# A change to a kernel

A Trainium2 kernel in raw Bass. Each change is traced through the code before it is run; then its result is given, and at the end why.

## The inputs

From the reference program:

~~~python
D_MODEL = 1024
BATCH = 1
SEQ = 2048
DEPTH = 1
D_MIX = D_MODEL
D_RET = D_MIX // 2
D_POOL = D_MIX - D_RET
RET_HEADS = 8
RET_HEAD_DIM = D_RET // RET_HEADS
RET_CHUNK = 128
ROPE_BASE = 10000.0
POOL_WINDOWS = (2, 4, 8, 16)
POOL_GROUPS = len(POOL_WINDOWS)
POOL_GROUP_DIM = D_POOL // POOL_GROUPS
D_IN_PROJ = 4 * D_RET + D_POOL
N_EXPERTS = 32
TOP_K = 4
D_EXPERT = D_MODEL
SWIGLU_LIMIT = 7.0
SWIGLU_ALPHA = 1.702
PLE_DIM = 256
NORM_EPS = 1e-5
GN_EPS = 1e-5
D_MIX_2 = D_MODEL
ATTN_WIDTH = D_MIX_2 // 2
SSM_WIDTH = D_MIX_2 - ATTN_WIDTH
QK_NOPE_DIM = 128
QK_ROPE_DIM = 64
V_HEAD_DIM = 128
N_ATTN_HEADS = ATTN_WIDTH // V_HEAD_DIM
Q_RANK = D_MODEL // 4
KV_RANK = D_MODEL // 8
ROPE_THETA = 10000.0
Q_BLOCK = 128
SSM_GROUP_CH = 16
SSM_GROUPS = SSM_WIDTH // SSM_GROUP_CH
SSM_STATE = 64
DT_MIN = 1e-3
DT_MAX = 1e-1
EPS = 1e-6
SPLITS = (Q_RANK, KV_RANK, QK_ROPE_DIM, ATTN_WIDTH, SSM_WIDTH, SSM_WIDTH)
D_IN = sum(SPLITS)
_drawn_inputs = setup_inputs
def setup_inputs(seed=0):
    out = dict(first_inputs(seed))
    for name, value in second_inputs(seed + 1).items():
        if name != "x":
            out[name + "_2"] = value
    return out
def setup_inputs(seed=0):
    import zlib
    import numpy as np
    out = dict(_drawn_inputs(seed))
    spreads = {}
    factors = {'expert_b_gate_up': 4.244,
     'expert_b_down': 3.424,
     'norm_ple_w': 37.163,
     's5_lam_re_2': 200.0,
     'b_glu_2': 8.0,
     's5_lam_im_2': 30.176,
     's5_log_dt_2': 31.552,
     's5_b_re_2': 41.736,
     's5_b_im_2': 42.016,
     's5_c_re_2': 41.368,
     's5_c_im_2': 41.968}
    for name, (base, spread) in spreads.items():
        noise = np.random.default_rng([zlib.crc32(name.encode()), seed]).standard_normal(out[name].shape)
        drawn = base * np.exp(spread * noise) if base else spread * noise
        out[name] = __import__('jax').numpy.asarray(drawn.astype(out[name].dtype))
    for name, factor in factors.items():
        out[name] = (out[name] * factor).astype(out[name].dtype)
    return out
~~~

## The kernel

This version passes the check below. Parts that the changes do not touch are left out, as marked.

~~~python
from contextlib import ExitStack
import math
import numpy as np
import concourse.bass as bass
from concourse import mybir
F32 = mybir.dt.float32
I32 = mybir.dt.int32
U32 = mybir.dt.uint32
ALU = mybir.AluOpType
ACT = mybir.ActivationFunctionType
AX = mybir.AxisListType.X
P = 128
SEQ, D = 2048, 1024
# ... lines 14 to 16 left out
D_RET, HEADS, HD = 512, 8, 64
# ... lines 18 to 30 left out
E, TOPK, CAP = 32, 4, SEQ
# ... lines 32 to 35 left out
class Chain:
    def __init__(self, eng, sem):
        self.eng, self.sem, self.base, self.n = eng, sem, 0, 0
    def start(self, base):
        self.base, self.n = base, 0
    def link(self, ins):
        self.n += 1
        ins.then_inc(self.sem, 1)
        self.eng.wait_ge(self.sem, self.base + self.n)
# ... lines 45 to 67 left out
def make_identity(pool, ch, ident, done):
    ch.link(pool.memset(ident, 0.0))
    pool.affine_select(out=ident, in_=ident, compare_op=ALU.not_equal, fill=1.0, base=0,
                       pattern=[[-1, P]], channel_multiplier=1).then_inc(done, 1)
def mixer_phase(nc, I, S):
    with ExitStack() as ctx:
        sb = lambda name, shape, dt=F32: ctx.enter_context(nc.sbuf_tensor(name, shape, dt))
        pb = lambda name, w: ctx.enter_context(nc.psum_tensor(name, [P, w], F32))
# ... lines 76 to 84 left out
        ident = sb("ident", [P, P])
# ... lines 86 to 88 left out
        before = sb("before", [P, P])
# ... lines 90 to 166 left out
        names = [f"w_in_rows{k}" for k in range(KD)] + """loads weights w_in_scaled pool_chain dve_setup act_setup pool_setup tables_in sines
            x_loaded xT_ps xT_sb sumsq1 rstd1_ready proj_ps proj_sb rope_done qk_ps qkT_sb qx_sb sc_ps kv_ps
            sT_sb state_new y_ps pl_ps pl_sb mx_ps mx_sb tanh_done ret_done ret_ps ret_sb o_ps h_half h_done sumsq2
            hn_done hn_ps hn_sb_done lg_ps mask_done ex_done rank_ps pos_done h_stored hn_stored
            dve_chain list_zeroed y_zeroed slots_seen totals_ps ends_ready """.split()
# ... lines 172 to 222 left out
        def _(pool):
            ch = Chain(pool, s["pool_chain"])
# ... lines 225 to 227 left out
            ch.link(pool.memset(ident[:, :], 0.0))
            ch.link(pool.affine_select(out=ident[:, :], in_=ident[:, :], compare_op=ALU.not_equal, fill=1.0, base=0,
# ... lines 230 to 237 left out
            for h in range(HEADS):
                half = slice(HD * (h % 2), HD * (h % 2) + HD)
# ... lines 240 to 259 left out
        def _(act):
# ... lines 261 to 267 left out
            def evacuate(t, par, n, has_prev):
# ... lines 269 to 273 left out
                if n < 2:
                    dst = qk[:, n * HEADS:(n + 1) * HEADS, :, :].rearrange("p h two f -> p (h two f)")
                else:
                    dst = vgu[:, par, (n - 2) * BANK:(n - 1) * BANK]
                act.activation(dst, PJ[n % 2][:, :], ACT.Copy, scale=rstd1[:, :]).then_inc(s["proj_sb"], 1)
# ... lines 279 to 282 left out
            def body(t, par, has_prev, has_next):
# ... lines 284 to 309 left out
                for n, done in enumerate(("h_half", "h_done")):
                    cols = slice(n * BANK, (n + 1) * BANK)
# ... lines 312 to 332 left out
            for h in range(HEADS):
                half = slice(HD * (h % 2), HD * (h % 2) + HD)
# ... lines 335 to 350 left out
        def _(dve):
            ch = Chain(dve, s["dve_chain"])
# ... lines 353 to 361 left out
            for g, w in enumerate(WINDOWS):
# ... lines 363 to 365 left out
                ch.link(dve.scalar_tensor_tensor(band[:, g, :], inside[:, :], 1.0 / w, ident[:, :],
# ... lines 367 to 370 left out
                ch.link(dve.tensor_tensor(band0[:, g, :], recip0[:, :], ident[:, :], ALU.subtract))
# ... lines 372 to 381 left out
            def inv_rms(src, ms, y, t_, eps, count):
                ch.link(dve.tensor_scalar(ms[:, :], src[:, :], 1.0 / count, eps, ALU.mult, ALU.add))
# ... lines 384 to 406 left out
            def body(t, par, has_prev, has_next):
# ... lines 408 to 430 left out
                dve.wait_ge(s["y_ps"], t + 1)
# ... lines 432 to 452 left out
                for n, done in enumerate(("h_half", "h_done")):
                    cols = slice(n * BANK, (n + 1) * BANK)
# ... lines 455 to 545 left out
        def _(pe):
            pe.wait_ge(s["pool_setup"], 2)
            def transpose_x(t, par, has_prev):
# ... lines 549 to 551 left out
                for k in range(KD):
                    mm = pe.transpose(TR[:, k * P:(k + 1) * P], x_sb[:, par, k * P:(k + 1) * P], ident[:, :])
# ... lines 554 to 563 left out
            def project_out(n, steps):
                for k in steps:
# ... lines 566 to 572 left out
            def body(t, par, has_prev, has_next):
# ... lines 574 to 580 left out
                for j in range(2 * PAIRS):
                    src = rot[:, 2 * j:2 * j + 2, :, :].rearrange("p h two f -> p (h two f)")
                    mm = pe.transpose(SC[:, j * P:(j + 1) * P], src, ident[:, :])
# ... lines 584 to 589 left out
                for h in range(HEADS):
                    half = slice(HD * (h % 2), HD * (h % 2) + HD)
# ... lines 592 to 604 left out
                for g in range(GROUPS):
                    ug = slice(2 * BANK + g * P, 2 * BANK + (g + 1) * P)
# ... lines 607 to 620 left out
                mm.then_inc(s["y_ps"], 1)
# ... lines 622 to 632 left out
                for a in range(PAIRS):
                    mm = pe.transpose(KV[:, a * P:(a + 1) * P], ret[:, 2 * a:2 * a + 2, :].rearrange("p h e -> p (h e)"), ident[:, :])
# ... lines 635 to 642 left out
                for k in range(KD):
                    mm = pe.transpose(SC[:, k * P:(k + 1) * P], hn_sb[:, k * P:(k + 1) * P], ident[:, :])
# ... lines 645 to 675 left out
A_PARTS = (slice(0, 4), slice(4, 6), slice(6, 8))
# ... lines 677 to 682 left out
        mm = pe.matmul(out, short(k), w_low(k), start=False, stop=(k == last))
    return mm
def expert_phase(nc, I, S):
    with ExitStack() as ctx:
        sb = lambda name, shape, dt=F32: ctx.enter_context(nc.sbuf_tensor(name, shape, dt))
        pb = lambda name, w: ctx.enter_context(nc.psum_tensor(name, [P, w], F32))
# ... lines 689 to 694 left out
        ident = sb("ident2", [P, P])
# ... lines 696 to 712 left out
        names = """ident_ready bf_zeroed rows_free ids_free ids_seen xT_ps x_hi_ready x_ready bg_in0 bg_in1 bg_in2
            bg_in3 bd_in hi_done lo_done gu_ps gu_taken gate_ready tanh_ready acted_ready aT_ps a_hi_ready a_ready y_ps y_taken
            y_stored y_seen dve_chain pool_chain""".split()
# ... lines 716 to 724 left out
        def read(eng, table, i, most):
            return eng.value_load(S[table][0:1, bass.ds(i, 1)], min_val=0, max_val=most)
        def experts(eng, first, mid, last):
            def mids(i):
                start, n = read(eng, "starts", i, MAX_TILES - 2), read(eng, "n_mid", i, most_mid)
                with eng.Fori(0, n) as t:
                    mid(i, t, eng.snap(start + t + 1, min_val=0, max_val=MAX_TILES - 1))
            def change(i):
                start, n = read(eng, "starts", i, MAX_TILES - 2), read(eng, "n_mid", i, most_mid)
                last(i, eng.snap(start + n + 1, min_val=0, max_val=MAX_TILES - 1), i + 1)
                first(i + 1, read(eng, "starts", i + 1, MAX_TILES - 2))
            n_long = read(eng, "n_long", 0, E - 2)
            first(0, 0)
            with eng.Fori(0, n_long) as i:
                mids(i)
                change(i)
            with eng.Fori(n_long, E - 1) as i:
                change(i)
            mids(E - 1)
            start, n = read(eng, "starts", E - 1, MAX_TILES - 2), read(eng, "n_mid", E - 1, most_mid)
            last(E - 1, eng.snap(start + n + 1, min_val=0, max_val=MAX_TILES - 1), None)
        def place(m):
            c, k0, k1 = UNITS[m]
            return c, slice(k0, k1), stage[:, m % STAGES, 0:k1 - k0, :]
# ... lines 749 to 768 left out
        def _(pool):
            ch = Chain(pool, s["pool_chain"])
            make_identity(pool, ch, ident[:, :], s["ident_ready"])
# ... lines 772 to 796 left out
        def _(act):
            def bias(i, c):
                e = read(act, "order", i, E - 1)
                cols = slice(c * BANK, (c + 1) * BANK)
# ... lines 801 to 810 left out
            def tanh_of(g, c, n=P):
                act.wait_ge(s["gate_ready"], g * GU_CHUNKS + (c + 1))
                if c == 0:
                    act.wait_ge(s["y_stored"], g * 16 + 16)
# ... lines 815 to 826 left out
            def store(i, g, more, n):
                row = nc.s_assert_within(act.snap(read(act, "rows64", i, Y_ROWS // HALF) * HALF + more), 0, Y_ROWS - P,
                                         skip_runtime_bounds_check_because="the tables' rows end at Y_ROWS")
                act.wait_ge(s["y_taken"], g + 2)
                act.dma_start(S["y"][bass.ds(row, n)], y_sb[0:n, :]).then_inc(s["y_stored"], 16)
# ... lines 832 to 901 left out
            act.sem_inc(s["y_stored"], 16)
# ... lines 903 to 912 left out
            act.wait_ge(s["y_stored"], total * 16 + 16)
            act.sem_inc(s["y_seen"], 1)
        @block.vector
        def _(dve):
            ch = Chain(dve, s["dve_chain"])
# ... lines 918 to 932 left out
            def gates(e, g, c, n=P):
# ... lines 934 to 939 left out
                cols = slice(c * BANK, (c + 1) * BANK)
# ... lines 941 to 952 left out
            def take_y(e, g, n=P):
                assert ch.n == (3 * GU_CHUNKS if n == P else EXPERT_LINKS - 1), ch.n
                if n == P:
                    dve.sem_inc(s["dve_chain"], EXPERT_LINKS - ch.n)
                dve.wait_ge(s["bd_in"], e * 16 + 16)
                dve.wait_ge(s["y_ps"], g + 1)
# ... lines 959 to 1043 left out
        def _(pe):
            def transpose_rows(g):
                pe.wait_ge(s["rows_in"], g * 16 + 16)
                for k in range(KD):
                    mm = pe.transpose(TX[:, k * P:(k + 1) * P], rows[:, k * P:(k + 1) * P], ident[:, :])
                mm.then_inc(s["xT_ps"], 1)
            def transpose_act(g, n):
                pe.wait_ge(s["acted_ready"], g * GU_CHUNKS + (2, 3, 4)[n])
                for k in range(A_PARTS[n].start, A_PARTS[n].stop):
                    mm = pe.transpose(TA[:, k % 4 * P:(k % 4 + 1) * P], acted[:, k * P:(k + 1) * P], ident[:, :])
# ... lines 1054 to 1065 left out
            def tile(i, g, n=P, new=False):
# ... lines 1067 to 1097 left out
                down(1, 2).then_inc(s["y_ps"], 1)
# ... lines 1099 to 1116 left out
def combine_phase(nc, I, S):
    with ExitStack() as ctx:
        sb = lambda name, shape, dt=F32: ctx.enter_context(nc.sbuf_tensor(name, shape, dt))
        pb = lambda name, w: ctx.enter_context(nc.psum_tensor(name, [P, w], F32))
# ... lines 1121 to 1128 left out
        ident = sb("ident3", [P, P])
        slots = [sb(f"slots{u}", [P, TOPK], I32) for u in range(2)]
        y_rows = sb("y_rows", [P, TOPK, D])
# ... lines 1132 to 1144 left out
        G = pb("G3", 2 * BANK)
        PP = pb("PP3", 2 * BANK)
        Z = [pb("Z0", BANK), pb("Z1", BANK)]
        names = """gains gate_in ple_in proj_in0 proj_in1 ident_ready gate_scaled proj_hi proj_lo y_seen y_used h_loaded h2_done hT_ps hT_sb pT_ps
            pT_sb sumsq_h rstd_h_ready g_ps tanh_done pp_ps h3_done sumsq_3 x2_done sumsq_2 rstd_2_ready x2T_ps x2_hi_ready x2T_sb
            z_ps z_sb x2_stored z_stored dve_chain pool_chain""".split()
# ... lines 1151 to 1198 left out
        def _(pool):
            ch = Chain(pool, s["pool_chain"])
            make_identity(pool, ch, ident[:, :], s["ident_ready"])
            def gather(t, par, has_prev):
# ... lines 1203 to 1207 left out
                for k in range(TOPK):
                    pool.indirect_dma_start(y_rows[:, k, :], None, S["y"], bass.IndirectOffsetOnAxis(
# ... lines 1210 to 1220 left out
        def _(act):
# ... lines 1222 to 1237 left out
            def gate(t):
                act.wait_ge(s["g_ps"], t + 1)
                act.wait_ge(s["rstd_h_ready"], t + 1)
                act.activation(tanh[:, 0:BANK], G[:, 0:BANK], ACT.Tanh, scale=rstd_h[:, :])
                act.activation(tanh[:, BANK:], G[:, BANK:], ACT.Tanh, scale=rstd_h[:, :]).then_inc(s["tanh_done"], 1)
# ... lines 1243 to 1290 left out
        def _(dve):
            ch = Chain(dve, s["dve_chain"])
# ... lines 1293 to 1298 left out
            def combine(t, par):
                dve.wait_ge(s["y_in"], t * (16 * TOPK) + 16 * TOPK)
                dve.wait_ge(s["h_loaded"], t * 32 + 32)
                for k in range(TOPK):
                    last = dve.scalar_tensor_tensor(h[:, par, :], y_rows[:, k, :], S["gates"][:, bass.ds(t * TOPK + k, 1)],
# ... lines 1304 to 1357 left out
        def _(pe):
            pe.wait_ge(s["ident_ready"], 1)
            def body(t, par, has_prev, has_next):
                if has_next:
# ... lines 1362 to 1364 left out
                    for k in range(KD):
                        mm = pe.transpose(TR[:, k * P:(k + 1) * P], h[:, par, k * P:(k + 1) * P], ident[:, :])
# ... lines 1367 to 1369 left out
                    for k in range(PLE // P):
                        mm = pe.transpose(PP[:, k * P:(k + 1) * P], p_sb[:, par, k * P:(k + 1) * P], ident[:, :])
# ... lines 1372 to 1377 left out
                    for n in range(2):
                        for k in range(KD):
                            mm = pe.matmul(G[:, n * BANK:(n + 1) * BANK], hT[:, k, :], w_gate[:, k, n * BANK:(n + 1) * BANK],
                                           start=(k == 0), stop=(k == KD - 1))
                    mm.then_inc(s["g_ps"], 1)
                if not is_step(t, 0):
                    pe.wait_ge(s["x2_done"], t)
                    for k in range(KD):
                        mm = pe.transpose(TR[:, k * P:(k + 1) * P], h[:, 1 - par, k * P:(k + 1) * P], ident[:, :])
# ... lines 1387 to 1415 left out
Z_ATTN = Z_GA
QUADS = TILES // 4
RANK = KV_RANK
def attention_phase(nc, I, S):
    with ExitStack() as ctx:
        sb = lambda name, shape, dt=F32: ctx.enter_context(nc.sbuf_tensor(name, shape, dt))
        pb = lambda name, w: ctx.enter_context(nc.psum_tensor(name, [P, w], F32))
# ... lines 1423 to 1430 left out
        ident = sb("ident4", [P, P])
# ... lines 1432 to 1468 left out
        names = """gains w_q_in w_kv_in positions z_in0 z_in1 z_in2 z_in3 ident_ready freq_ready bf_zeroed w_ready wT_ps wT_sb abs_ps abs_sb
            angles_ready sines sumsq kr2_ready scaled zT_ps zT_act zT_dve
            qn_ps qn_hi_ready qn_ready qr_ps qr2_ready qrT_ps qr_hi_ready qr_ready sc_ps max_done exp_done
            pt_ps pt_act pt_dve oT_ps oT_sb o_ps o_done o_seen o_stored dve_chain pool_chain""".split()
# ... lines 1473 to 1480 left out
        def _(sp):
# ... lines 1482 to 1486 left out
            for g in range(QUADS):
                src = S["z"][g * BANK:(g + 1) * BANK, 0:Z_ATTN].rearrange("(t p) d -> p t d", p=P)
                sp.dma_start(z_in[:, 4 * g:4 * g + 4, :], src).then_inc(z_ins[g], 16)
# ... lines 1490 to 1499 left out
        def _(pool):
            ch = Chain(pool, s["pool_chain"])
            make_identity(pool, ch, ident[:, :], s["ident_ready"])
# ... lines 1503 to 1509 left out
        def _(act):
# ... lines 1511 to 1524 left out
            for g in range(QUADS):
                cols = slice(g * BANK, (g + 1) * BANK)
                for i, dst in enumerate((kr_hi[:, cols], c_hi[:, cols], zqT[:, 0, cols], zqT[:, 1, cols])):
                    act.wait_ge(s["zT_ps"], 4 * g + i + 1)
                    act.activation(dst, SC[:, i * BANK:(i + 1) * BANK], ACT.Copy).then_inc(s["zT_act"], 1)
# ... lines 1530 to 1570 left out
        def _(dve):
            ch = Chain(dve, s["dve_chain"])
# ... lines 1573 to 1607 left out
            for g in range(QUADS):
                cols = slice(g * BANK, (g + 1) * BANK)
# ... lines 1610 to 1667 left out
        def _(pe):
            pe.wait_ge(s["ident_ready"], 1)
            pe.wait_ge(s["w_ready"], 1)
            for k in range(2):
                for h in range(A_HEADS):
                    n = k * A_HEADS + h
                    pe.transpose(SC[:, n * P:(n + 1) * P], w_uq[:, k, h, 0:NOPE], ident[:, :])
            for h in range(A_HEADS):
                mm = pe.transpose(SC[:, 2 * BANK + h * P:2 * BANK + (h + 1) * P], w_ukv[:, h, 0:NOPE], ident[:, :])
# ... lines 1677 to 1683 left out
            for g in range(QUADS):
                for i in range(4):
# ... lines 1686 to 1691 left out
                    for j in range(4):
                        t = 4 * g + j
                        src = (kr2[:, t, :, :].rearrange("p two d -> p (two d)"), c_rows(t), z_in[:, t, 0:P], z_in[:, t, P:2 * P])[i]
                        mm = pe.transpose(SC[:, i * BANK + j * P:i * BANK + (j + 1) * P], src, ident[:, :])
                    mm.then_inc(s["zT_ps"], 1)
            def q_nope(t):
                tok = slice(t * P, (t + 1) * P)
# ... lines 1699 to 1702 left out
            def q_rope(t):
                tok = slice(t * P, (t + 1) * P)
# ... lines 1705 to 1708 left out
            def q_turn(t):
                pe.wait_ge(s["qr2_ready"], t + 1)
                for h in range(A_HEADS):
                    mm = pe.transpose(Q[:, h * P:(h + 1) * P], qr2[:, h, :, :].rearrange("p two d -> p (two d)"), ident[:, :])
# ... lines 1713 to 1720 left out
            def scores(t, par, h):
# ... lines 1722 to 1726 left out
                for c in range(4):
                    cols = slice(c * BANK, (c + 1) * BANK)
# ... lines 1729 to 1734 left out
            def body(t, par, has_prev, has_next):
                for h in range(A_HEADS):
# ... lines 1737 to 1744 left out
                    def turn(j):
                        for kt in range(4 * j, 4 * j + 4):
                            mm = pe.transpose(PT[j % 2][:, kt % 4 * P:(kt % 4 + 1) * P],
                                              probs[:, h % 2, kt * P:(kt + 1) * P], ident[:, :])
# ... lines 1749 to 1786 left out
GS, GC, NS = 32, 16, 64
QS = GS // 2
DQ = 2 * QS
T = 8
CHUNKS = SEQ // T
CT = CHUNKS // P
SLOTS = T + 1
RUN = 16
RUNS = CHUNKS // RUN
# ... lines 1796 to 1813 left out
def s5_phase(nc, I, S):
    with ExitStack() as ctx:
# ... lines 1816 to 1819 left out
        X = sb("X", [P, CHUNKS + 1, 2, DQ])
        U = sb("U", [P, GS, CHUNKS])
        G = sb("G", [P, DQ, 2, SLOTS * GC])
        x_flat = X[:, :, :, :].rearrange("p c r q -> p (c r q)")
        u_rows = x_flat[:, 0:CT * T * SSM_W].rearrange("p (a s d) -> p a s d", a=CT, s=T)
        free = CT * T * SSM_W
        tmp_a = [x_flat[:, free + n * 2048:free + (n + 1) * 2048].rearrange("p (q s h) -> p q s h", q=QS, s=T) for n in range(2)]
        free += 2 * 2048
        part_g = QS // 4
        g_size = part_g * SLOTS * GC
        tmp_g = [x_flat[:, free + n * g_size:free + (n + 1) * g_size].rearrange("p (q s h) -> p q s h", q=part_g, s=SLOTS)
                 for n in range(2)]
        free += 2 * g_size
        b_raw, C = [x_flat[:, free + n * 2 * DQ * GC:free + (n + 1) * 2 * DQ * GC].rearrange("p (r q h) -> p r q h", r=2, q=DQ)
                    for n in range(2)]
        A1 = region_a[:, :].rearrange("p (q r m) -> p q r m", q=DQ, r=2)
        toep = region_a[:, :].rearrange("p (d g m) -> p d g m", d=2, g=GS)
        A1T = region_b[:, :].rearrange("p (q r m) -> p q r m", q=DQ, r=2)
        c_nat = region_b[:, 0:16 * P].rearrange("p (n two m) -> p n two m", n=16, two=2)
        W = region_b[0:GC, :].rearrange("p (d g m) -> p d g m", d=2, g=GS)
        y_rows = region_b[:, :].rearrange("p (a s d) -> p a s d", a=CT, s=T)
        u_perm = region_a[:, T * SSM_W:2 * T * SSM_W].rearrange("p (g s h) -> p g s h", g=GS, s=T)
        raw = region_b[0:DQ, 16 * P:19 * P].rearrange("p (n m) -> p n m", n=3)
        logdt = sb("logdt", [DQ, 2])
        per_state = sb("per_state", [P, 2 * QS * RUNS])
        cut = lambda at, n: per_state[:, at * DQ:(at + n) * DQ].rearrange("p (n q) -> p n q", n=n)
        par_, fac = cut(10, 3), cut(13, 2)
        lre, dt, mag, ang, turns, sin, cos, den, num, t5 = [cut(n, 1)[:, 0, :] for n in range(10)]
        pw = sb("pw", [P, SLOTS, 2, DQ])
        pw_t = [region_a[:, n * 8 * DQ:(n + 1) * 8 * DQ].rearrange("p (n r q) -> p n r q", n=4, r=2) for n in range(2)]
        b_bar = sb("b_bar", [P, 2, DQ, GC])
        b_t = [region_a[:, (1 + n) * DQ * GC:(2 + n) * DQ * GC].rearrange("p (q h) -> p q h", q=DQ) for n in range(2)]
        skip = sb("skip", [P, GS])
        ident = sb("ident5", [P, P])
        lr2 = sb("lr2", [P, 2, DQ])
        li2 = sb("li2", [P, 2, DQ])
        st = [sb(f"st{n}", [P, 2, DQ]) for n in range(2)]
        run_f = [sb(f"run_f{n}", [P, 2, DQ]) for n in range(2)]
        skip_m = toep[:, 1, 0:8, :]
# ... lines 1859 to 1865 stand in the diff
        block = ctx.enter_context(nc.Block())
        def states_in(eng, q):
            src = PS[q % 4][:, :].rearrange("p (r c) -> p r c", r=2)
            dst = X[:, 1:CHUNKS + 1, :, q] if q < QS else X[:, 0:CHUNKS, :, q]
            dst = dst.rearrange("p c r -> p r c")
# ... lines 1871 to 1881 stand in the diff
        POOL_G = 5
        def out_tables(eng, ch, d, part, tmp):
            qs = slice(d * QS + part * part_g, d * QS + (part + 1) * part_g)
            shape = [P, part_g, SLOTS, GC]
            order = slice(None, None, -1 if d else 1)
            p = [pw[:, order, r, qs].rearrange("p s q -> p q s").unsqueeze(3).to_broadcast(shape) for r in range(2)]
            c = [C[:, r, qs, :].unsqueeze(2).to_broadcast(shape) for r in range(2)]
            out = [G[:, qs, r, :].rearrange("p q (s h) -> p q s h", h=GC) for r in range(2)]
            eng.tensor_tensor(tmp[0], c[0], p[0], ALU.mult)
            ch.link(eng.tensor_tensor(tmp[1], c[1], p[1], ALU.mult))
            ch.link(eng.tensor_tensor(out[0], tmp[0], tmp[1], ALU.subtract))
            eng.tensor_tensor(tmp[0], c[0], p[1], ALU.mult)
            ch.link(eng.tensor_tensor(tmp[1], c[1], p[0], ALU.mult))
            ch.link(eng.tensor_tensor(tmp[0], tmp[0], tmp[1], ALU.add))
            ch.link(eng.tensor_scalar(out[1], tmp[0], -1.0, None, ALU.mult))
        @block.sync
        def _(sp):
            for n, name in enumerate(("s5_lam_re_2", "s5_lam_im_2")):
                sp.dma_start(raw[:, n, :], I[name][0].rearrange("d (q g) p -> (d q) (g p)", g=2)).then_inc(s["params"], 16)
            sp.dma_start(logdt[:, :], I["s5_log_dt_2"][0].rearrange("d (q g) -> (d q) g", g=2)).then_inc(s["params"], 16)
            for r, name in enumerate(("s5_c_re_2", "s5_c_im_2")):
                for d in range(2):
                    src = I[name][0, d].rearrange("g h p -> (g h) p").rearrange("(b r) p -> r b p", r=P)
                    n = (r * 2 + d) * 4
                    for dup in range(2):
                        sp.dma_start(c_nat[:, n:n + 4, dup, :], src).then_inc(s["c_in"], 16)
            for r, name in enumerate(("s5_b_re_2", "s5_b_im_2")):
                for d in range(2):
                    src = I[name][0, d].rearrange("(q g) p h -> q (g p) h", g=2).rearrange("q r h -> r q h")
                    sp.dma_start(b_raw[:, r, d * QS:(d + 1) * QS, :], src).then_inc(s["b_in"], 16)
            u_t = S["z"].rearrange("(a c s) d -> a c s d", a=CT, s=T)
            for a in range(CT):
                sp.dma_start(u_rows[:, a, :, :], u_t[a, :, :, Z_U:Z_GS]).then_inc(s["u_in"], 16)
            for k in range(T):
                src = I["s5_d_2"][0].rearrange("(g h) -> h g", h=GC)
                sp.dma_start(skip[k * GC:(k + 1) * GC, :], src).then_inc(s["skip_in"], 16)
            sp.wait_ge(s["w_sb"], 16)
            sp.wait_ge(s["toep_zero"], 1)
            for k in range(T):
                rows = slice(k * GC, (k + 1) * GC)
# ... lines 1922 to 1932 stand in the diff
            make_identity(pool, ch, ident[:, :], s["ident_ready"])
            pool.wait_ge(s["powers_ready"], 1)
            pool.wait_ge(s["C_ready"], 1)
            for d, part in G_PARTS[0:POOL_G]:
                out_tables(pool, ch, d, part, tmp_g)
            pool.sem_inc(s["G_ready"], 1)
            pool.wait_ge(s["a_ps"], 16)
            ch.link(pool.memset(region_a[:, :], 0.0))
            pool.sem_inc(s["toep_zero"], 1)
            pool.wait_ge(s["skip_in"], 16 * T)
            pool.wait_ge(s["toep_in"], 16 * 2 * T)
            ch.link(pool.tensor_tensor(toep[:, 0, :, :], toep[:, 0, :, :], toep[:, 1, :, :], ALU.add))
            for b in range(GS // 8):
                gs = slice(8 * b, 8 * b + 8)
                ch.link(pool.tensor_tensor(skip_m, ident[:, :].unsqueeze(1).to_broadcast([P, 8, P]),
                                           skip[:, gs].unsqueeze(2).to_broadcast([P, 8, P]), ALU.mult))
                ch.link(pool.tensor_tensor(toep[:, 0, gs, :], toep[:, 0, gs, :], skip_m, ALU.add))
            pool.sem_inc(s["M_ready"], 1)
        @block.scalar
        def _(act):
            act.wait_ge(s["raw_ps"], 1)
            act.activation(par_[:, :, :], PS[0][:, 0:3 * DQ], ACT.Copy).then_inc(s["raw_sb"], 1)
            act.wait_ge(s["ang_ready"], 1)
            act.activation(sin, ang, ACT.Sin)
            act.activation(cos, ang, ACT.Sin, scale=0.5).then_inc(s["sines"], 1)
            for n in range(4):
                act.wait_ge(s["c_ps"], n + 1)
                r, d = n // 2, n % 2
                src = PS[1 + n][:, :].rearrange("p (q g h) -> p q g h", g=2, h=GC)
                for g2 in range(2):
                    hp = slice(NS * g2, NS * g2 + NS)
                    last = act.activation(C[hp, r, d * QS:(d + 1) * QS, :], src[hp, :, g2, :], ACT.Copy)
            last.then_inc(s["C_ready"], 1)
            for n in range(16):
                a, b = n // 8, n % 8
                if b == 0:
                    act.wait_ge(s["u_in"], 16 * CT)
                    if a > 0:
                        act.wait_ge(s["u_ps"], n)
                    act.activation(u_perm, u_rows[:, a, :, :].rearrange("p s (g h) -> p g s h", h=GC),
                                   ACT.Copy).then_inc(s["u_by_group"], 1)
                act.wait_ge(s["u_ps"], n + 1)
                act.activation(U[:, 4 * b:4 * b + 4, a * P:(a + 1) * P],
                               PS[5 + n % 3][:, :].rearrange("p (g c) -> p g c", g=4), ACT.Copy).then_inc(s["u_sb"], 1)
            for n in range(16):
                act.wait_ge(s["a_ps"], n + 1)
                act.activation(A1T[:, 2 * n:2 * n + 2, :, :], PS[1 + n % 4][:, :], ACT.Copy).then_inc(s["a_sb"], 1)
            act.wait_ge(s["G_ready"], 2)
            for q in range(0, DQ, 2):
                act.wait_ge(s["s_ps"], q + 1)
                states_in(act, q).then_inc(s["s_act"], 1)
            for n in range(16):
                act.wait_ge(s["w_ps"], n + 1)
# ... lines 1986 to 1995 stand in the diff
            tt = lambda out, a, b, op: dve.tensor_tensor(out, a, b, op)
            dve.wait_ge(s["params"], 48)
            dve.tensor_copy(raw[:, 2, :].rearrange("q (g p) -> q g p", g=2),
                            logdt[:, :].unsqueeze(2).to_broadcast([DQ, 2, NS])).then_inc(s["raw_ready"], 1)
            im = par_[:, 1, :]
            dve.wait_ge(s["raw_sb"], 1)
            dve.tensor_scalar(lre, par_[:, 0, :], -1e-4, None, ALU.min)
            ch.link(dve.tensor_copy(dt, par_[:, 2, :]))
            exact_exp(dve, ch, dt, num, t5, den)
            tt(mag, lre, dt, ALU.mult)
            ch.link(tt(ang, im, dt, ALU.mult))
            reduce_angles(dve, ch, ang, turns)
            dve.sem_inc(s["ang_ready"], 1)
            exact_exp(dve, ch, mag, num, t5, den)
            tt(den, lre, lre, ALU.mult)
            ch.link(tt(t5, im, im, ALU.mult))
            ch.link(tt(den, den, t5, ALU.add))
            ch.link(dve.reciprocal(den, den))
            dve.wait_ge(s["sines"], 1)
            ch.link(tt(cos, cos, cos, ALU.mult))
            ch.link(dve.tensor_scalar(cos, cos, -2.0, 1.0, ALU.mult, ALU.add))
            dve.memset(pw[:, 0, 0, :], 1.0)
            dve.memset(pw[:, 0, 1, :], 0.0)
            tt(pw[:, 1, 0, :], mag, cos, ALU.mult)
            ch.link(tt(pw[:, 1, 1, :], mag, sin, ALU.mult))
            ch.link(dve.tensor_scalar(num, pw[:, 1, 0, :], -1.0, None, ALU.add))
            tt(fac[:, 0, :], num, lre, ALU.mult)
            ch.link(tt(t5, pw[:, 1, 1, :], im, ALU.mult))
            ch.link(tt(fac[:, 0, :], fac[:, 0, :], t5, ALU.add))
# ... lines 2025 to 2038 left out
            for r in range(2):
                dve.tensor_copy(lr2[:, r, :], pw[:, T, 0, :])
            dve.tensor_copy(li2[:, 0, :], pw[:, T, 1, :])
            dve.tensor_scalar(li2[:, 1, :], pw[:, T, 1, :], -1.0, None, ALU.mult)
            dve.wait_ge(s["b_in"], 64)
            f = [fac[:, r, :].unsqueeze(2).to_broadcast([P, DQ, GC]) for r in range(2)]
# ... lines 2045 to 2049 left out
            shape = [P, QS, T, GC]
            for d in range(2):
                if d == 1:
                    dve.wait_ge(s["u_ps"], 16)
                qs = slice(d * QS, (d + 1) * QS)
                powers = pw[:, 0:T, :, qs] if d else pw[:, T - 1::-1, :, qs]
                p = [powers[:, :, r, :].rearrange("p s q -> p q s").unsqueeze(3).to_broadcast(shape) for r in range(2)]
                b = [b_bar[:, r, qs, :].unsqueeze(2).to_broadcast(shape) for r in range(2)]
                for r, op in ((0, ALU.subtract), (1, ALU.add)):
                    tt(tmp_a[0], b[r], p[0], ALU.mult)
                    ch.link(tt(tmp_a[1], b[1 - r], p[1], ALU.mult))
                    ch.link(tt(A1[:, qs, r, :].rearrange("p q (s h) -> p q s h", h=GC), tmp_a[0], tmp_a[1], op))
# ... lines 2062 to 2069 left out
            dve.memset(X[:, 0, :, 0:QS], 0.0)
            dve.memset(X[:, CHUNKS, :, QS:], 0.0)
# ... lines 2072 to 2076 left out
            fwd, bwd = slice(0, QS), slice(QS, DQ)
            views = (X[:, 1:CHUNKS + 1, :, fwd].rearrange("p (n i) r q -> p n i r q", i=RUN),
                     X[:, 0:CHUNKS, :, bwd].rearrange("p (n i) r q -> p n i r q", i=RUN))
            by_run = lambda ap, runs: ap[:, 0:runs * 2 * QS].rearrange("p (n r q) -> p n r q", n=runs, r=2)
            bank = lambda n, runs: by_run(PS[n], runs)
            other = lambda d, runs: by_run((pw[:, :, :, :].rearrange("p s r q -> p (s r q)"), per_state)[d], runs)
            def at(side, i):
                return views[side][:, :, bass.ds(i if side == 0 else i * -1 + (RUN - 1), 1), :, :].squeeze(2)
            def times(factor, side, runs):
                return factor[:, :, (fwd, bwd)[side]].unsqueeze(1).to_broadcast([P, runs, 2, QS])
            def advance(old, new, runs, extra):
                for d in range(2):
                    tt(bank(2 + d, runs), old[d], times(lr2, d, runs), ALU.mult)
# ... lines 2090 to 2092 left out
                if extra is not None:
                    for d in range(2):
                        last = tt(bank(2 + d, runs), bank(2 + d, runs), extra[d], ALU.add)
                    ch.link(last)
                for d in range(2):
                    last = tt(new[d], bank(2 + d, runs), other(d, runs)[:, :, ::-1, :], ALU.add)
                ch.link(last)
            base = ch.base + ch.n
            with dve.Fori(1, RUN) as i:
                ch.start(i * 3 + (base - 3))
                old, new = [[at(d, i + n) for d in range(2)] for n in (-1, 0)]
# ... lines 2104 to 2112 left out
                ch.link(dve.tensor_scalar(run_li, run_li, 2.0, None, ALU.mult))
                ch.link(tt(run_lr, st[0][:, :, :], st[1][:, :, :], ALU.subtract))
            base = ch.base + ch.n
            with dve.Fori(1, RUNS) as n:
                ch.start(n * 3 + (base - 3))
                ends = [[views[0][:, bass.ds(n + m, 1), RUN - 1, :, :].squeeze(1) for m in (-1, 0)],
                        [views[1][:, bass.ds(n * -1 + (RUNS - 1 - m), 1), 0, :, :].squeeze(1) for m in (-1, 0)]]
                for d in range(2):
                    tt(st[0][:, :, (fwd, bwd)[d]], ends[d][0], run_lr[:, :, (fwd, bwd)[d]], ALU.mult)
                for d in range(2):
                    last = tt(st[1][:, :, (fwd, bwd)[d]], ends[d][0], run_li[:, :, (fwd, bwd)[d]], ALU.mult)
                ch.link(last)
                for d in range(2):
                    last = tt(st[0][:, :, (fwd, bwd)[d]], st[0][:, :, (fwd, bwd)[d]], ends[d][1], ALU.add)
                ch.link(last)
                for d in range(2):
                    last = tt(ends[d][1], st[0][:, :, (fwd, bwd)[d]], st[1][:, ::-1, (fwd, bwd)[d]], ALU.add)
                ch.link(last)
            ch.start(base + (RUNS - 1) * 3)
            carry = [bank(4 + d, RUNS - 1) for d in range(2)]
            tt_in = (views[0][:, 0:RUNS - 1, RUN - 1, :, :], views[1][:, 1:RUNS, 0, :, :])
            for d in range(2):
                last = dve.tensor_copy(carry[d], tt_in[d])
            ch.link(last)
            base = ch.base + ch.n
            with dve.Fori(0, RUN - 1) as i:
                ch.start(i * 3 + base)
                advance(carry, carry, RUNS - 1, None)
                for d in range(2):
                    runs = at(d, i)[:, 1:RUNS] if d == 0 else at(d, i)[:, 0:RUNS - 1]
# ... lines 2143 to 2152 stand in the diff
            pe.wait_ge(s["raw_ready"], 1)
            for n in range(3):
                mm = pe.transpose(PS[0][:, n * DQ:(n + 1) * DQ], raw[:, n, :], ident[0:DQ, 0:DQ])
            mm.then_inc(s["raw_ps"], 1)
            pe.wait_ge(s["c_in"], 16 * 8)
            for n in range(16):
                mm = pe.transpose(PS[1 + n // 4][:, n % 4 * P:(n % 4 + 1) * P],
                                  c_nat[:, n, :, :].rearrange("p two m -> p (two m)"), ident[:, :])
                if n % 4 == 3:
                    mm.then_inc(s["c_ps"], 1)
            for n in range(16):
                a, b = n // 8, n % 8
                if n > 2:
                    pe.wait_ge(s["u_sb"], n - 2)
                pe.wait_ge(s["u_by_group"], a + 1)
                for g in range(4):
                    src = u_perm[:, 4 * b + g, :, :].rearrange("p s h -> p (s h)")
                    mm = pe.transpose(PS[5 + n % 3][:, g * P:(g + 1) * P], src, ident[:, :])
                mm.then_inc(s["u_ps"], 1)
            pe.wait_ge(s["C_ready"], 1)
            for n in range(16):
                pe.wait_ge(s["A1_ready"], n // 8 + 1)
                if n > 3:
                    pe.wait_ge(s["a_sb"], n - 3)
                for m in range(4):
                    mm = pe.transpose(PS[1 + n % 4][:, m * P:(m + 1) * P], A1[:, 2 * n + m // 2, m % 2, :], ident[:, :])
                mm.then_inc(s["a_ps"], 1)
            pe.wait_ge(s["a_sb"], 16)
            pe.wait_ge(s["u_sb"], 16)
            for q in range(DQ):
                if q > 3:
                    if q % 2 == 0:
                        pe.wait_ge(s["s_act"], q // 2 - 1)
                    else:
                        pe.wait_ge(s["s_dve"], q // 2 - 1)
                for g2 in range(2):
                    for r in range(2):
                        mm = pe.matmul(PS[q % 4][NS * g2:NS * g2 + NS, r * CHUNKS:(r + 1) * CHUNKS],
                                       A1T[:, q, r, NS * g2:NS * g2 + NS], U[:, 2 * (q % QS) + g2, :], start=True, stop=True)
                mm.then_inc(s["s_ps"], 1)
            pe.wait_ge(s["s_act"], DQ // 2)
            pe.wait_ge(s["s_dve"], DQ // 2)
            for n in range(16):
                d, g2 = n // 8, n % 2
                hp = slice(NS * g2, NS * g2 + NS)
                if n > 1:
                    pe.wait_ge(s["w_sb"], n - 1)
                for g in range(4):
                    q = d * QS + n % 8 // 2 * 4 + g
                    for r in range(2):
                        mm = pe.matmul(PS[n % 2][0:GC, g * P:(g + 1) * P], b_bar[hp, r, q, :],
                                       G[hp, q, r, d * GC:(d + T) * GC], start=(r == 0), stop=(r == 1))
# ... lines 2205 to 2231 stand in the diff
    with ExitStack() as ctx:
        sb = lambda name, shape, dt=F32: ctx.enter_context(nc.sbuf_tensor(name, shape, dt))
        pb = lambda name, w: ctx.enter_context(nc.psum_tensor(name, [P, w], F32))
        sem = lambda name: ctx.enter_context(nc.semaphore(name))
        KS = SSM_W // P
        w_in = sb("w_6", [P, KS * SSM_W + KD * D])
        w_hi = sb("w_6_hi", [P, KS * SSM_W + KD * D], F32R)
        w_lo = sb("w_6_lo", [P, KS * SSM_W + KD * D], BF16)
        glu = lambda w: w[:, 0:KS * SSM_W].rearrange("p (k d) -> p k d", k=KS)
        outw = lambda w: w[:, KS * SSM_W:].rearrange("p (k d) -> p k d", k=KD)
        gain_out = sb("gain_out6", [P, KD])
        gain_post = sb("gain_post", [P, D])
        b_glu = sb("b_glu", [P, SSM_W])
        ident = sb("ident6", [P, P])
        y_in = sb("y_in", [P, 2, SSM_W])
        g_in = sb("g_in", [P, 2, 2, SSM_W])
        a_in = sb("a_in", [P, 2, ATTN_W])
        x2 = sb("x2_6", [P, 2, D])
        poly = sb("poly", [P, SSM_W])
        tanh_y = sb("tanh_y", [P, SSM_W])
        gelu = sb("gelu", [P, SSM_W])
        g_hi, g_lo, g_bf = (sb(n, [P, KS, P], t) for n, t in (("g_hi", F32R), ("g_lo", F32R), ("g_bf", BF16)))
        pre = sb("pre6", [P, SSM_W])
        tanh_p = sb("tanh_p", [P, SSM_W])
        ssm = sb("ssm6", [P, SSM_W])
        tanh_g = sb("tanh_g6", [P, 2, SSM_W])
        silu = sb("silu", [P, 2, 2, SSM_W])
        sq_a, sq_s, sq_o = (sb(n, [P, w], mybir.dt.bfloat16) for n, w in
                            (("sq_a", ATTN_W), ("sq_s", SSM_W), ("sq_o", D)))
        ss = sb("ss6", [P, 2, 2])
# ... lines 2262 to 2272 left out
        names = """gains glu_in out_in ident_ready w_high w_low in_loaded x_loaded poly_ready tanh_y_ready gelu_ready gT_ps g_hi_ready gT_sb gl_ps
            pre_ready tanh_p_ready ssm_ready sumsq sumsq_a tanh_g_ready silu_ready cat_ready cT_ps c_hi_ready cT_sb o_ps sumsq_o out_ready
            out_seen out_stored dve_chain pool_chain""".split()
# ... lines 2276 to 2279 left out
        z_t, a_t, y_t, x_t, out_t = tiles(S["z"]), tiles(S["attn"]), tiles(S["ssm"]), tiles(S["x2"]), tiles(S["out"])
        per_in = 64
        @block.sync
        def _(sp):
            def load(t, par):
                tile = bass.ds(t, 1)
                sp.dma_start(y_in[:, par, :], y_t[tile].squeeze(0)).then_inc(s["in_loaded"], 16)
# ... lines 2287 to 2332 left out
        def _(pool):
            make_identity(pool, Chain(pool, s["pool_chain"]), ident[:, :], s["ident_ready"])
# ... lines 2335 to 2389 left out
        def _(dve):
            ch = Chain(dve, s["dve_chain"])
# ... lines 2392 to 2485 left out
        def _(pe):
            pe.wait_ge(s["ident_ready"], 1)
            def body(t, par, has_prev, has_this, reused):
                if has_this:
                    pe.wait_ge(s["gelu_ready"], t + 1)
                    for k in range(KS):
                        mm = pe.transpose(TG[:, k * P:(k + 1) * P], gelu[:, k * P:(k + 1) * P], ident[:, :])
                    mm.then_inc(s["gT_ps"], 1)
                if has_prev:
                    pe.wait_ge(s["cat_ready"], t)
                    for k in range(KD):
                        mm = pe.transpose(TC[:, k * P:(k + 1) * P], cat[:, k // KS, k % KS * P:(k % KS + 1) * P], ident[:, :])
# ... lines 2498 to 2506 left out
                if has_prev:
# ... lines 2508 to 2512 left out
                    for n in range(2):
                        cols = slice(n * BANK, (n + 1) * BANK)
# ... lines 2515 to 2526 left out
def two_blocks(nc, I, out):
    with ExitStack() as ctx:
        sb = lambda name, shape, dt: ctx.enter_context(nc.sbuf_tensor(name, shape, dt))
        dram = lambda name, shape, dt=F32: nc.dram_tensor(name, shape, dt, kind="Internal").ap()
        S = {
# ... lines 2532 to 2570 left out
~~~

## The check

Each version is built for the chip and then run in the instruction-level simulator with its race detector on. The run must end, and the outputs must be finite and agree with the reference within bounds. A version can fail by a data race, a semaphore race, a deadlock, NaN or inf, wrong values, a read of memory that it has not written, or a refusal by the build. The simulator fills memory that was never written with NaN and refuses most reads of bytes that still belong to an earlier tile.

## Change 1, to the kernel above

~~~diff
--- before.py
+++ after.py
@@ -1859,7 +1859,7 @@
         PS = [ctx.enter_context(nc.psum_tensor(f"PS{n}", [P, BANK], F32)) for n in range(8)]
         names = """params b_in c_in u_in skip_in ident_ready raw_ps raw_sb ang_ready sines c_ps C_ready u_ps
             u_sb u_by_group powers_ready b_ready G_ready A1_ready a_ps a_sb s_ps s_act s_dve scan_done w_ps w_sb toep_zero toep_in M_ready
-            y_ps y_act y_dve y_stored dve_chain pool_chain raw_ready""".split()
+            y_ps yt_act yt_dve yt_ps y_act y_dve y_stored dve_chain pool_chain raw_ready""".split()
         s = {n: sem("s_" + n) for n in names}
         ctx.enter_context(nc.allow_non_contiguous_dma(reason="small parameter tables"))
         ctx.callback(clear_semaphores, nc, s)
@@ -1871,11 +1871,11 @@
             if q % 2 == 0:
                 return eng.activation(dst, src, ACT.Copy)
             return eng.tensor_copy(dst, src)
-        def outputs(eng, a, b, g2):
-            bank = PS[2 * ((4 * a + b) % 2) + g2 + 2]
-            src = bank[:, :].rearrange("c (j s h) -> c j s h", j=4, s=T)
-            dst = y_rows[:, a, :, :].rearrange("c s (b j g h) -> c b g j s h", b=4, j=4, g=2)[:, b, g2]
-            if g2 == 0:
+        yT = [toep[:, 1, 4 * n:4 * n + 4, :].rearrange("p g m -> p (g m)").rearrange("p (g c) -> p g c", g=2) for n in range(2)]
+        def turned_back(eng, n, a):
+            src = PS[4 + 2 * (n % 2) + a][:, 0:2 * P].rearrange("c (g s h) -> c g s h", g=2, s=T)
+            dst = y_rows[:, a, :, 2 * GC * n:2 * GC * (n + 1)].rearrange("c s (g h) -> c g s h", g=2)
+            if a == 0:
                 return eng.activation(dst, src, ACT.Copy)
             return eng.tensor_copy(dst, src)
         G_PARTS = [(d, part) for d in range(2) for part in range(4)]
@@ -1922,11 +1922,12 @@
                 sp.dma_start(toep[rows, 0, :, k * GC:], W[:, 0, :, 0:(T - k) * GC]).then_inc(s["toep_in"], 16)
                 sp.dma_start(toep[rows, 1, :, 0:(k + 1) * GC], W[:, 1, :, (T - 1 - k) * GC:]).then_inc(s["toep_in"], 16)
             y_t = S["ssm"].rearrange("(a c s) d -> a c s d", a=CT, s=T)
-            for a in range(CT):
-                sp.wait_ge(s["y_act"], 4 * (a + 1))
-                sp.wait_ge(s["y_dve"], 4 * (a + 1))
-                sp.dma_start(y_t[a], y_rows[:, a, :, :]).then_inc(s["y_stored"], 16)
-            sp.wait_ge(s["y_stored"], 16 * CT)
+            for k in range(4):
+                sp.wait_ge(s["y_act"], 4 * (k + 1))
+                sp.wait_ge(s["y_dve"], 4 * (k + 1))
+                for a in range(CT):
+                    sp.dma_start(y_t[a][:, :, k * P:(k + 1) * P], y_rows[:, a, :, k * P:(k + 1) * P]).then_inc(s["y_stored"], 16)
+            sp.wait_ge(s["y_stored"], 16 * 4 * CT)
         @block.gpsimd
         def _(pool):
             ch = Chain(pool, s["pool_chain"])
@@ -1986,10 +1987,16 @@
                 d, first = n // 8, n % 8 // 2 * 8 + n % 2
                 act.activation(W[:, d, first:first + 7:2, :], PS[n % 2][0:GC, :].rearrange("p (g m) -> p g m", g=4),
                                ACT.Copy).then_inc(s["w_sb"], 1)
-            for a in range(CT):
-                for b in range(4):
-                    act.wait_ge(s["y_ps"], 2 * (4 * a + b) + 1)
-                    outputs(act, a, b, 0).then_inc(s["y_act"], 1)
+            for n in range(QS):
+                act.wait_ge(s["y_ps"], n + 1)
+                if n > 1:
+                    act.wait_ge(s["yt_ps"], n - 1)
+                act.activation(yT[n % 2][:, 0, :], PS[2 * (n % 2)][:, 0:CHUNKS], ACT.Copy).then_inc(s["yt_act"], 1)
+                if n > 0:
+                    act.wait_ge(s["yt_ps"], n)
+                    turned_back(act, n - 1, 0).then_inc(s["y_act"], 1)
+            act.wait_ge(s["yt_ps"], QS)
+            turned_back(act, QS - 1, 0).then_inc(s["y_act"], 1)
         @block.vector
         def _(dve):
             ch = Chain(dve, s["dve_chain"])
@@ -2143,10 +2150,16 @@
                     last = tt(runs, runs, carry[d], ALU.add)
                 ch.link(last)
             dve.sem_inc(s["scan_done"], 1)
-            for a in range(CT):
-                for b in range(4):
-                    dve.wait_ge(s["y_ps"], 2 * (4 * a + b) + 2)
-                    outputs(dve, a, b, 1).then_inc(s["y_dve"], 1)
+            for n in range(QS):
+                dve.wait_ge(s["y_ps"], n + 1)
+                if n > 1:
+                    dve.wait_ge(s["yt_ps"], n - 1)
+                dve.tensor_copy(yT[n % 2][:, 1, :], PS[2 * (n % 2) + 1][:, 0:CHUNKS]).then_inc(s["yt_dve"], 1)
+                if n > 0:
+                    dve.wait_ge(s["yt_ps"], n)
+                    turned_back(dve, n - 1, 1).then_inc(s["y_dve"], 1)
+            dve.wait_ge(s["yt_ps"], QS)
+            turned_back(dve, QS - 1, 1).then_inc(s["y_dve"], 1)
         @block.tensor
         def _(pe):
             pe.wait_ge(s["ident_ready"], 1)
@@ -2205,27 +2218,34 @@
                 mm.then_inc(s["w_ps"], 1)
             pe.wait_ge(s["M_ready"], 1)
             pe.wait_ge(s["scan_done"], 1)
-            for a in range(CT):
-                for b in range(4):
-                    n = 4 * a + b
-                    if n > 1:
-                        pe.wait_ge(s["y_act"], n - 1)
-                        pe.wait_ge(s["y_dve"], n - 1)
-                    mms = [None, None]
-                    for j in range(4):
+            def turn_back(n):
+                pe.wait_ge(s["yt_act"], n + 1)
+                pe.wait_ge(s["yt_dve"], n + 1)
+                if n > 1:
+                    pe.wait_ge(s["y_act"], n - 1)
+                    pe.wait_ge(s["y_dve"], n - 1)
+                for a in range(CT):
+                    for g2 in range(2):
+                        mm = pe.transpose(PS[4 + 2 * (n % 2) + a][:, g2 * P:(g2 + 1) * P], yT[n % 2][:, g2, a * P:(a + 1) * P], ident[:, :])
+                mm.then_inc(s["yt_ps"], 1)
+            for n in range(QS):
+                if n > 1:
+                    pe.wait_ge(s["yt_act"], n - 1)
+                    pe.wait_ge(s["yt_dve"], n - 1)
+                out = [PS[2 * (n % 2) + g2][:, 0:CHUNKS] for g2 in range(2)]
+                for g2 in range(2):
+                    pe.matmul(out[g2], toep[:, 0, 2 * n + g2, :], U[:, 2 * n + g2, :], start=True, stop=False)
+                for d in range(2):
+                    q = d * QS + n
+                    for r in range(2):
                         for g2 in range(2):
-                            g = 8 * b + 2 * j + g2
                             hp = slice(NS * g2, NS * g2 + NS)
-                            out = PS[2 * (n % 2) + g2 + 2][:, j * P:(j + 1) * P]
-                            pe.matmul(out, U[:, g, a * P:(a + 1) * P], toep[:, 0, g, :], start=True, stop=False)
-                            for d in range(2):
-                                q = d * QS + g // 2
-                                steps = slice(a * P + d, a * P + d + P)
-                                for r in range(2):
-                                    mms[g2] = pe.matmul(out, X[hp, steps, r, q], G[hp, q, r, (1 - d) * GC:(1 - d + T) * GC],
-                                                        start=False, stop=(d == 1 and r == 1))
-                    mms[0].then_inc(s["y_ps"], 1)
-                    mms[1].then_inc(s["y_ps"], 1)
+                            mm = pe.matmul(out[g2], G[hp, q, r, (1 - d) * GC:(1 - d + T) * GC], X[hp, d:d + CHUNKS, r, q],
+                                           start=False, stop=(d == 1 and r == 1))
+                mm.then_inc(s["y_ps"], 1)
+                if n > 0:
+                    turn_back(n - 1)
+            turn_back(QS - 1)
 HALVINGS = (0.5, 0.125)
 GELU_A, GELU_S = 0.044715, math.sqrt(2.0 / math.pi)
 def output_phase(nc, I, S):
~~~

### Trace

1. The hunks in order:
- Names: adds semaphores `yt_act`, `yt_dve` and `yt_ps`.
- Helper: `outputs` goes. `yT[0..1]` comes, on `toep[:, 1, 0:8, :]`, with `turned_back`, which reads `PS[4 + 2*(n%2) + a]` and writes `y_rows`.
- SP: eight stores by column block `k` and half `a`, thresholds 4(k+1), final wait 16\*4\*CT.
- Scalar: 16 trips, copying `PS[2*(n%2)]` to `yT[n%2][:, 0]`, then turning back half 0.
- Vector: the same with `PS[2*(n%2)+1]`, `yT[n%2][:, 1]` and half 1.
- Tensor: operands swapped so that outputs are [(s h), chunk] in `PS[0..3]`, then transposes into `PS[4..7]`.

2. Semaphores. The list grows from 37 names to 40, and the Trainium skill's overview gives 256 per NeuronCore. All three come from `names`, so they exist and are cleared with the rest. No SBUF or PSUM tensor is added.

3. Does `yT` overlay live bytes? `toep` is "p (d g m)" with d=2, g=32, m=128. `yT[0]` covers d=1 groups 0..3 and `yT[1]` groups 4..7, 512 elements each, viewed as 2 x 256. That is exactly `skip_m`. Pool last reads it in `toep[:, 0, gs, :] + skip_m`, linked by `ch.link` before `pool.sem_inc(s["M_ready"], 1)`. The DMAs into d=1 are covered by Pool's `toep_in` wait for 256. PE waits `M_ready`, and the first `yT` write waits `y_ps` 1, raised after that. The matmuls read only `toep[:, 0, ...]`. The overlay is ordered.

4. Matmul shapes and algebra. Old: `U[:, g, chunks]` stationary and `toep[:, 0, g, :]` moving give [chunk, (s h)]. New: `toep[:, 0, 2n+g2, :]` is [128,128] stationary and `U[:, 2n+g2, :]` is [128,256] moving, giving [128,256], the transpose. The state term has `G[hp,q,r,(1-d)*16:(9-d)*16]` as [64,128] stationary and `X[hp, d:d+256, r, q]` as [64,256] moving. For d=1 the index runs 1..256 of 257 slots. The old q was `d*QS + g//2`; with g=2n+g2 that is `d*QS+n`, as now. The old step offset was d, as now. Output width is 256 fp32, half a bank. The strided moving operand is a speed matter.

5. Accumulation groups. For each n two groups are open at once, `out[0]` and `out[1]`, in banks 0/1 or 2/3. Each has its own `start=True` at the toep matmul, and the four later ones carry `start=False`, with `stop` at d=1, r=1. The PSUM page's zero region is one bank, so neither clears the other. Do different row tiles meet in one bank? Rows 0..63 always write `out[0]` and rows 64..127 always `out[1]`. The full-height matmul before them shares row groups with both. No two disjoint row tiles write one bank.

6. First use of each bank. Banks 0 and 1 were not used by the old output loop; their last user is the W stage. Scalar raises `w_sb` to 16, SP waits 16, SP's DMAs raise `toep_in`, Pool waits it, and PE waits `M_ready`. Closed. Banks 2 and 3 hold the scan scratch, `bank(2 + d, ...)`, and 4 and 5 the carry; Vector's last operation is linked before `scan_done`, which PE waits. Banks 6 and 7 last held U transposes, and PE waited `u_sb` 16. Bank 4 also held A1 transposes, guarded by `a_sb` 16.

7. Reuse of output banks. At n=2, PE waits `yt_act` 1 and `yt_dve` 1: the copies of n=0 out of banks 0 and 1. At n=9 it waits 8, trips 0..7, and 7 is the last user of banks 2 and 3. At n=15 it waits 14, trips 0..13. The single `y_ps` increment sits on the last matmul, for g2=1; may Vector or Scalar start while the g2=0 bank is unfinished? The tensor engine page states that matmuls complete in program order, so this closes.

8. Reuse of `yT`. Scalar at n=2 waits `yt_ps` 1, meaning `turn_back(0)` has read `yT[0]`. At n=15 it waits 14, meaning `turn_back(13)`. Vector does the same for the other half. Before reading, `turn_back(n)` waits both `yt_act` and `yt_dve` at n+1, covering both writers.

9. Reuse of turned banks. `turn_back(0)` uses banks 4 and 5, `turn_back(1)` 6 and 7. `turn_back(2)` waits `y_act` 1 and `y_dve` 1, the evacuations of trip 0; `turn_back(15)` waits 14, trips 0..13. Scalar reads bank a=0 and Vector a=1, so the two never read one bank together. The reads wait `yt_ps` n, raised on the last of four transposes. Two transposes per bank, each possibly clearing bits, do not accumulate, so earlier columns keep their data.

10. Do the three engines lock? PE: matmuls 0, matmuls 1, `turn_back(0)` needs `yt_act` 1, given by Scalar trip 0 on `y_ps` 1. Scalar trip 1: copy on `y_ps` 2, then waits `yt_ps` 1, which `turn_back(0)` gives. PE n=2 needs `yt_act` 1, held. `turn_back(1)` needs 2, from the copy in Scalar trip 1, ahead of its turned-back read. Middle, n=8: `turn_back(7)` needs `yt_act` 8 (trip 7) and `y_act` 6 (turned 0..5, finished in trip 6). End: `turn_back(15)` needs `yt_act` 16 and `y_act` 14; Scalar's trip 15 copies, then waits `yt_ps` 15 from `turn_back(14)`, and finally 16. Both consumers finish with 16 increments. No cycle.

11. Output layout. A transpose of `yT[n%2][:, g2, a*P:(a+1)*P]` yields [chunk, (s h)] at columns g2\*128. `turned_back` views 256 columns as (g s h) with h=16 and writes channels 32n+16g2+h at step s. The old view gave 128b+32j+16g2+h, equal with n=4b+j. Both sides have a partition dim and three free dims, 2 x 8 x 16. fp32 PSUM reads are legal on both engines.

12. `y_rows` over W. Both are in `region_b`. The DMAs reading W finish before Pool passes `toep_in`, hence before `y_ps`. Earlier readers of `A1T` are PE matmuls behind `s_act` and `s_dve`.

13. Stores. k=0 waits 4 on both counters: trips 0..3, channels 0..127. k=3 waits 16, the total. Later engine writes touch other columns. Eight DMAs add 128, and 16\*4\*2 is 128; only the full total is awaited, so the shared semaphore cannot mislead. `y_t[a][:, :, k*P:(k+1)*P]` is [128,8,128], matching the source.

14. Ready operands. G passed through `G_ready` to Scalar and then `s_act` to PE. X is behind `scan_done`. No fault stands. The riskiest new access is the PE write to banks 0 and 1, which the old loop never used; PE's `M_ready` wait closes it through `toep_in` and `w_sb`. The forecast is a pass.

Verdict before the run: it passes the check (chance of passing: 93 in 100).

### Result

The version passed the check. It also gave the right result on a Trainium2 chip.

## Why change 1 passed

A near version failed with a data race:

~~~text
PsumBankConflict: PSUM bank conflict (core 0): Activation READ(PS4) and the earlier DVE READ(PS4) both use PSUM bank 4, partitions 0-31, and nothing orders them: the earlier instruction is DVE instruction #5897 and engine Activation is only synchronized with DVE instructions through #5895.
Prior Instruction I-16993 : DVE TensorCopy wait:S[s_yt_ps]>=1 out=[dt.float32@region_b_set+4096:[[8192, 128], [16, 2], [512, 8], [1, 16]]] in=[dt.float32@PS4_set+256:[[512, 128], [1, 256]]]  update:S[s_y_dve]++1
[cut]
~~~

From that version to this one:

~~~diff
--- before.py
+++ after.py
@@ -1874,5 +1874,5 @@
         yT = [toep[:, 1, 4 * n:4 * n + 4, :].rearrange("p g m -> p (g m)").rearrange("p (g c) -> p g c", g=2) for n in range(2)]
         def turned_back(eng, n, a):
-            src = PS[4 + n % 2][:, a * 2 * P:(a + 1) * 2 * P].rearrange("c (g s h) -> c g s h", g=2, s=T)
+            src = PS[4 + 2 * (n % 2) + a][:, 0:2 * P].rearrange("c (g s h) -> c g s h", g=2, s=T)
             dst = y_rows[:, a, :, 2 * GC * n:2 * GC * (n + 1)].rearrange("c s (g h) -> c g s h", g=2)
             if a == 0:
@@ -2227,6 +2227,5 @@
                 for a in range(CT):
                     for g2 in range(2):
-                        at = (2 * a + g2) * P
-                        mm = pe.transpose(PS[4 + n % 2][:, at:at + P], yT[n % 2][:, g2, a * P:(a + 1) * P], ident[:, :])
+                        mm = pe.transpose(PS[4 + 2 * (n % 2) + a][:, g2 * P:(g2 + 1) * P], yT[n % 2][:, g2, a * P:(a + 1) * P], ident[:, :])
                 mm.then_inc(s["yt_ps"], 1)
             for n in range(QS):
~~~

The place most likely to break is the turned-back pair. After one `yt_ps` increment Scalar and Vector may both read PSUM at once, and neither waits for the other.

In this version `turned_back` reads `PS[4 + 2 * (n % 2) + a]`. Scalar calls it with a=0 (banks 4 and 6) and Vector with a=1 (banks 5 and 7), so the unordered reads never share a bank. PE's transposes write the same indices. PE's waits on `y_act` and `y_dve` at n - 1 guard the rewrite of each bank two trips later.

The near version read `PS[4 + n % 2]`, columns a\*256 to a\*256+256, so both engines read one bank at different columns. The message names that: a DVE read of `PS4_set+256`, behind `wait:S[s_yt_ps]>=1`, and an Activation read of PS4 with nothing between them. The DVE instruction is trip 0's a=1 copy. The Activation instruction is not printed; it is likely trip 0's a=0 copy, since PE's waits order later users of bank 4.

The rule comes from the message and from the PSUM skill page: two engines on one bank and quadrant collide, reads against reads and disjoint columns included. The near version on the chip: not run.

The trace in hindsight. Step 9 decided it: "Scalar reads bank a=0 and Vector a=1, so the two never read one bank together". That is the exact property the near version lacks. Recounted: 37 names become 40, `toep_in` reaches 256, the eight stores add 128, and turn_back(15) waits for 14. Step 14's statement about G rests partly on left-out lines, since the Vector share of `G_ready` is not printed. The simulator run settles the ordering doubts of steps 6 to 10 for the checker; the chip run separately gave the right result. Step 14 ranked the first write to banks 0 and 1 as riskiest, while the near version shows the shared turned-back bank was the closer danger; step 9 had already closed it.

To carry over. When a change lets Scalar and Vector each evacuate part of a PSUM result after the same semaphore value, work out the bank index for both engines on each trip. Disjoint columns of one bank are not enough, even when both accesses are reads.
